# Start of the gate/up phase: placement of the second RMS row scale, the first weight sums and the operand preparation under a fixed ACT/DVE order

A Trainium2 kernel in Tile, reviewed for correctness before it was run.

## The reference

~~~python
import math
import jax, jax.numpy as jnp
from jax import lax
import numpy as np
D_MODEL = 2048
BATCH = 1
SEQ = 512
DEPTH = 1
DEC_BATCH = 1
DEC_SEQ = 64
PAST_LEN = 512
CHUNK = 64
N_HEADS = 8
HEAD_DIM = 128
ATTN_W = N_HEADS * HEAD_DIM
CONV_GROUPS = 8
CONV_CH = D_MODEL - ATTN_W
CONV_WIDTH = 3
IN_COLS = 3 * ATTN_W + 3 * CONV_CH
D_FF = ((8 * D_MODEL + 3 * 256 - 1) // (3 * 256)) * 256
QBLOCK = 128
EPS = 1e-6
kernel_name = "stick_breaking_shortconv_hybrid_stream_step"
def rmsnorm(x, g):
    xf = x.astype(jnp.float32)
    y = xf * lax.rsqrt(jnp.mean(xf * xf, axis=-1, keepdims=True) + EPS) * g.astype(jnp.float32)
    return y.astype(x.dtype)
def stick_breaking(q, k, v, q_pos, k_pos):
    z = jnp.einsum('bqhd,bkhd->bhqk', q.astype(jnp.float32), k.astype(jnp.float32)) / math.sqrt(HEAD_DIM)
    mask = (k_pos[None, :] < q_pos[:, None])[None, None]
    log_1mb = jnp.where(mask, jax.nn.log_sigmoid(-z), 0.0)
    after = lax.cumsum(log_1mb, axis=3, reverse=True) - log_1mb
    w = jnp.where(mask, jnp.exp(jax.nn.log_sigmoid(z) + after), 0.0)
    return jnp.einsum('bhqk,bkhd->bqhd', w.astype(v.dtype), v)
def stick_breaking_blocks(q, k, v, q_offset):
    B, T, H, Dh = q.shape
    k_pos = jnp.arange(k.shape[1])
    if T <= QBLOCK:
        return stick_breaking(q, k, v, q_offset + jnp.arange(T), k_pos)
    nb = T // QBLOCK
    qb = q.reshape(B, nb, QBLOCK, H, Dh).transpose(1, 0, 2, 3, 4)
    starts = q_offset + jnp.arange(nb) * QBLOCK
    out = lax.map(lambda a: stick_breaking(a[0], k, v, a[1] + jnp.arange(QBLOCK), k_pos), (qb, starts))
    return out.transpose(1, 0, 2, 3, 4).reshape(B, T, H, Dh)
def hybrid_layer(x, k_past, v_past, conv_past, g_norm1, w_in, g_q, g_k, conv_w,
                 g_attn_out, g_conv_out, w_out, g_norm2, w_gate, w_up, w_down):
    B, T, _ = x.shape
    P = k_past.shape[1]
    hn = rmsnorm(x, g_norm1)
    proj = hn @ w_in
    q, k, v, gb, gc, hc = jnp.split(proj, [ATTN_W, 2 * ATTN_W, 3 * ATTN_W,
                                           3 * ATTN_W + CONV_CH, 3 * ATTN_W + 2 * CONV_CH], axis=-1)
    q = rmsnorm(q.reshape(B, T, N_HEADS, HEAD_DIM), g_q)
    k = rmsnorm(k.reshape(B, T, N_HEADS, HEAD_DIM), g_k)
    v = v.reshape(B, T, N_HEADS, HEAD_DIM)
    k_all = jnp.concatenate([k_past.astype(k.dtype), k], axis=1)
    v_all = jnp.concatenate([v_past.astype(v.dtype), v], axis=1)
    o_attn = stick_breaking_blocks(q, k_all, v_all, P).reshape(B, T, ATTN_W)
    u = gc * hc
    padded = jnp.concatenate([conv_past.astype(u.dtype), u], axis=1)
    conv = (conv_w[0] * padded[:, 0:T] + conv_w[1] * padded[:, 1:T + 1]
            + conv_w[2] * padded[:, 2:T + 2])
    o_conv = gb * conv
    new_conv = padded[:, -(CONV_WIDTH - 1):]
    mix = jnp.concatenate([rmsnorm(o_attn, g_attn_out), rmsnorm(o_conv, g_conv_out)], axis=-1)
    x = x + mix @ w_out
    h2 = rmsnorm(x, g_norm2)
    x = x + (jax.nn.silu(h2 @ w_gate) * (h2 @ w_up)) @ w_down
    return x, k, v, new_conv
def setup_inputs(seed: int = 0) -> dict:
    key = jax.random.key(seed)
    ks = jax.random.split(key, 20)
    f32 = jnp.float32
    nrm = lambda k, shape, s: jax.random.normal(k, shape, f32) * s
    return {
        "x_prompt": nrm(ks[0], (BATCH, SEQ, D_MODEL), 1.0),
        "x_sample": nrm(ks[1], (DEC_BATCH, DEC_SEQ, D_MODEL), 1.0),
        "cache_k": nrm(ks[2], (DEPTH, DEC_BATCH, PAST_LEN, N_HEADS, HEAD_DIM), 1.0),
        "cache_v": nrm(ks[3], (DEPTH, DEC_BATCH, PAST_LEN, N_HEADS, HEAD_DIM), 1.0),
        "state_conv": nrm(ks[4], (DEPTH, DEC_BATCH, CONV_WIDTH - 1, CONV_CH), 1.0),
        "g_norm1": 1.0 + nrm(ks[5], (DEPTH, D_MODEL), 0.01),
        "w_in": nrm(ks[6], (DEPTH, D_MODEL, IN_COLS), D_MODEL ** -0.5),
        "g_q": 1.0 + nrm(ks[7], (DEPTH, HEAD_DIM), 0.01),
        "g_k": 1.0 + nrm(ks[8], (DEPTH, HEAD_DIM), 0.01),
        "conv_w": nrm(ks[9], (DEPTH, CONV_WIDTH, CONV_CH), CONV_WIDTH ** -0.5),
        "g_attn_out": 1.0 + nrm(ks[10], (DEPTH, ATTN_W), 0.01),
        "g_conv_out": 1.0 + nrm(ks[11], (DEPTH, CONV_CH), 0.01),
        "w_out": nrm(ks[12], (DEPTH, D_MODEL, D_MODEL), D_MODEL ** -0.5),
        "g_norm2": 1.0 + nrm(ks[13], (DEPTH, D_MODEL), 0.01),
        "w_gate": nrm(ks[14], (DEPTH, D_MODEL, D_FF), D_MODEL ** -0.5),
        "w_up": nrm(ks[15], (DEPTH, D_MODEL, D_FF), D_MODEL ** -0.5),
        "w_down": nrm(ks[16], (DEPTH, D_FF, D_MODEL), D_FF ** -0.5),
    }
def reference(x_prompt, x_sample, cache_k, cache_v, state_conv, g_norm1, w_in, g_q, g_k,
              conv_w, g_attn_out, g_conv_out, w_out, g_norm2, w_gate, w_up, w_down):
    yp, ys = x_prompt, x_sample
    kp_l, vp_l, cp_l, ks_l, vs_l, cs_l = [], [], [], [], [], []
    for l in range(DEPTH):
        wts = (g_norm1[l], w_in[l], g_q[l], g_k[l], conv_w[l], g_attn_out[l], g_conv_out[l],
               w_out[l], g_norm2[l], w_gate[l], w_up[l], w_down[l])
        kp0 = jnp.zeros((yp.shape[0], 0, N_HEADS, HEAD_DIM), yp.dtype)
        cp0 = jnp.zeros((yp.shape[0], CONV_WIDTH - 1, CONV_CH), yp.dtype)
        yp, kp, vp, cp = hybrid_layer(yp, kp0, kp0, cp0, *wts)
        ys, kn, vn, cn = hybrid_layer(ys, cache_k[l], cache_v[l], state_conv[l], *wts)
        kp_l.append(kp); vp_l.append(vp); cp_l.append(cp)
        ks_l.append(kn); vs_l.append(vn); cs_l.append(cn)
    k_prompt = jnp.stack(kp_l); v_prompt = jnp.stack(vp_l); conv_prompt = jnp.stack(cp_l)
    k_sample = jnp.stack(ks_l); v_sample = jnp.stack(vs_l); conv_sample = jnp.stack(cs_l)
    return (yp, ys, k_prompt, v_prompt, conv_prompt, k_sample, v_sample, conv_sample)
_drawn_inputs = setup_inputs
def setup_inputs(seed=0):
    import zlib
    import numpy as np
    out = dict(_drawn_inputs(seed))
    spreads = {}
    factors = {'g_norm1': 3.739,
     'g_q': 8.0,
     'g_k': 5.404,
     'g_attn_out': 47.129,
     'g_conv_out': 43.536,
     'g_norm2': 31.593,
     'state_conv': 3.977}
    for name, (base, spread) in spreads.items():
        noise = np.random.default_rng([zlib.crc32(name.encode()), seed]).standard_normal(out[name].shape)
        drawn = base * np.exp(spread * noise) if base else spread * noise
        out[name] = __import__('jax').numpy.asarray(drawn.astype(out[name].dtype))
    for name, factor in factors.items():
        out[name] = (out[name] * factor).astype(out[name].dtype)
    return out
~~~

## The kernel before

This version passed the check below.

Parts that the change does not touch are left out, as marked.

~~~python
import heapq
import math
from contextlib import ExitStack
import concourse.bass as bass
import concourse.tile as tile
from concourse import mybir
from concourse.masks import make_identity
from concourse._compat import with_exitstack
F32 = mybir.dt.float32
F32R = mybir.dt.float32r
AF = mybir.ActivationFunctionType
ALU = mybir.AluOpType
PSUM = bass.MemoryType.PSUM
P = 128
TP = 512
TS = 64
T = TP + TS
HALF = T // 2
HALVES = ((0, HALF), (HALF, T))
D = 2048
KD = D // P
NH = 8
AW = NH * P
NG = 8
CW = NG * P
FF = 5632
NFF = FF // P
CH = 4
EPS = 1e-6
NEG = -1.0e30
QB = TP // P
NP = KD // 2
NFP = NFF // 2
DC = D // 256
SLOTS = 7
FORMS = 7
STD = 2
DOWN = (
# ... lines 39 to 80 left out
):
# ... lines 82 to 90 left out
    const = ctx.enter_context(tc.tile_pool(name="const", bufs=1, side="left"))
    wpool = ctx.enter_context(tc.tile_pool(name="wpool", bufs=2, side="left"))
    rpool = ctx.enter_context(tc.tile_pool(name="rpool", bufs=1, side="left"))
    tmp = ctx.enter_context(tc.tile_pool(name="tmp", bufs=2, side="left"))
    lpad = ctx.enter_context(tc.tile_pool(name="lpad", bufs=1, side="left"))
    lpad.tile([P, 8], F32, name="lpad_t")
    rpad = ctx.enter_context(tc.tile_pool(name="rpad", bufs=1, side="right"))
    rpad.tile([P, 56], F32, name="rpad_t")
    acon = tc.alloc_tile_pool(name="acon", bufs=1, side="left")
# ... lines 100 to 106 left out
    ps_pj = ctx.enter_context(tc.tile_pool(name="ps_pj", bufs=3, space=PSUM))
# ... lines 108 to 119 left out
    UNITS = [(kind, fp, 0, NP) for fp in range(NFP) for kind in ("gate", "up")]
    NGU = len(UNITS)
# ... lines 122 to 125 left out
    raw_tile = {"A": wpool.tile([P, 2, 2048], F32, tag="raw", name="raw_a", bufs=1)}
# ... lines 127 to 130 left out
    def weight_split(i):
        nk, ncol = specs[i][1:]
        hi = wpool.tile([P, 2048], F32R, tag="whi", name=f"whi{i}")[:, : nk * ncol]
        lo = wpool.tile([P, 2048], F32R, tag="wlo", name=f"wlo{i}")[:, : nk * ncol]
# ... lines 135 to 169 left out
    def product(ps, whi, wlo, csl, two, nk, i):
        for k in range(nk):
            step(ps, whi, wlo, csl, two, k, nk, i)
            pipe.tick()
    def split(hi, lo, src, lo_eng=None):
        nc.scalar.copy(out=hi, in_=src)
        (lo_eng or nc.vector).tensor_tensor(out=lo, in0=src, in1=hi.bitcast(F32), op=ALU.subtract)
    def parts(name):
        t = tmp.tile([P, 2, HALF], F32R, tag="hl", name=name)
        return t[:, 0], t[:, 1]
    ident = const.tile([P, P], F32, name="ident")
    make_identity(nc, ident)
    acA = acon.tile([P, 6, P], F32, tag="ac", name="acA")
    onef = acA[:, 0, :]
    nc.vector.memset(onef, 1.0)
    oner = const.tile([P, P], F32R, name="oner")
    nc.vector.tensor_copy(oner, onef)
    neg1r = acon.tile([P, P], F32R, name="neg1r")
# ... lines 188 to 193 left out
    trir = acon.tile([P, P], F32R, name="trir")
# ... lines 195 to 206 left out
    ps_z = tc.alloc_tile_pool(name="ps_z", bufs=1, space=PSUM)
    def misc(name):
        return ps_z.tile([P, 512], F32, tag="misc", name=name, bufs=2)
# ... lines 210 to 219 left out
    g1c = const.tile([P, KD], F32, name="g1c")
    vec = const.tile([P, P], F32, name="vec")
    gqs = const.tile([P, 1], F32, name="gqs")
# ... lines 223 to 228 left out
    nhalf = const.tile([P, 5], F32, name="nhalf")
# ... lines 230 to 232 left out
    xpool = tc.alloc_tile_pool(name="xpool", bufs=1, side="right")
    xt = [xpool.tile([P, 2, 2, 2, HALF], F32R, tag=f"x{j}", name=f"x_{j}") for j in range(NP)]
# ... lines 235 to 237 left out
    apool = tc.alloc_tile_pool(name="apool", bufs=1, side="left")
    o_half = [apool.tile([P, NH // 2, T], F32, tag=tag, name=f"o_{tag}") for tag in ("oa", "ob")]
    o_attn = [o_half[h // 4][:, h % 4, :] for h in range(NH)]
    hpool = tc.alloc_tile_pool(name="hpool", bufs=1, side="left")
    vraw = hpool.tile([P, P], F32, name="vraw")
    nc.vector.memset(vraw, 0.0)
    g1raw = hpool.tile([KD, P], F32, name="g1raw")
    R1 = rpool.tile([P, T], F32, tag="R", name="R1", bufs=2)
    XCH = ((0, 1), (1, 2), (2, 4), (4, 6), (6, 8), (8, 12), (12, 16))
    SCH = ((0, 4), (4, 8), (8, 16))
    ssx = rpool.tile([P, 5, len(XCH)], F32, name="ssx")
# ... lines 249 to 252 left out
    def load_x(c):
        k0, k1 = XCH[c]
        xin[c] = hpool.tile([P, 4, (k1 - k0) * P], F32, name=f"xin{c}")
        nc.sync.dma_start(out=xin[c], in_=xp[:, k0 * P : k1 * P].rearrange("(i p) c -> p i c", p=P))
    def load_s(c):
        k0, k1 = SCH[c]
        xsn[c] = hpool.tile([TS, (k1 - k0) * P], F32, name=f"xsn{c}")
# ... lines 260 to 266 left out
    def turn_x(kt, c, k, sc, pss):
        psx = ps_z.tile([P, 512], F32, tag=f"z{kt % 3}", name=f"psx{kt}")
# ... lines 269 to 272 left out
        elif kt < KD - 1:
            st = hpool.tile([P, T], F32, tag="st", name=f"st{kt}", bufs=7)
        else:
            st = rpool.tile([P, T], F32, tag="R", name=f"st{kt}", bufs=2)
# ... lines 277 to 298 left out
    LAG = 3
    stores = []
    with tc.manual_schedule(engines={mybir.EngineType.Activation, mybir.EngineType.DVE, mybir.EngineType.SP}):
# ... lines 302 to 324 left out
        q0ps = [ps_pj.tile([P, HALF], F32, tag="pj", name="pj") for _ in HALVES]
# ... lines 326 to 361 left out
        ssr = rpool.tile([P, 5], F32, name="ssr")
        nc.vector.reduce_sum(out=ssr, in_=ssx, axis=mybir.AxisListType.X)
        nc.vector.tensor_scalar(out=ssr, in0=ssr, scalar1=1.0 / D, scalar2=EPS, op0=ALU.mult, op1=ALU.add)
        rst = rpool.tile([P, 5], F32, name="rst")
# ... lines 366 to 376 left out
    def rsqrt_mean(dst, src, n, width, ms=None, t=None):
        if ms is None:
            ms = tmp.tile([P, HALF], F32, tag="ms", name="ms", bufs=1)[:, :width]
            t = tmp.tile([P, HALF], F32, tag="t", name="t", bufs=1)[:, :width]
        y = tmp.tile([P, HALF], F32, tag="y", name="y")[:, :width]
# ... lines 382 to 392 left out
    UW = T + 4
    cpool = tc.alloc_tile_pool(name="cpool", bufs=1, reuse_waits="tile", side="left")
    cpool.tile([P, 48], F32, name="cpad_t")
    UC = 2 * (UW + 4)
    xs_out = cpool.tile([P, UC], F32R, tag="uc", name="xs_out")[:, : 4 * HALF].rearrange(
        "p (q f t) -> p q f t", q=2, f=2)
    t1 = tc.alloc_tile_pool(name="t1", bufs=1, reuse_waits="tile", side="left")
    dg = t1.tile([P, 5, P], F32, tag="vtok", name="dg")
# ... lines 401 to 405 left out
    def project(evac, banks=(None, None), defer=None, then=None):
# ... lines 407 to 409 left out
        for bank, (a, b) in zip(banks, HALVES):
            if bank:
                ps = ps_z.tile([P, 512], F32, tag=bank, name="pjz")[:, :HALF]
            else:
                ps = ps_pj.tile([P, HALF], F32, tag="pj", name="pj")
# ... lines 415 to 419 left out
    def add_squares(acc, src, first):
        if first:
            nc.scalar.activation(out=acc, in_=src, func=AF.Square)
        else:
            sq = tmp.tile([P, HALF], F32, tag="sq", name="sqm")
# ... lines 425 to 427 left out
    def put_mix(g, i, src, gcol, acc, first):
# ... lines 429 to 431 left out
        else:
            t = tmp.tile([P, 2, HALF], F32R, tag="hl", name="mx")
# ... lines 434 to 438 left out
    def head_forms():
# ... lines 440 to 447 left out
        for k in range(NH // 2):
# ... lines 449 to 468 left out
            if k == 1:
                bt["raw"] = apool.tile([P, 2048], F32, tag="oa", name="raw_c")
                assert cwanted[0] == (1, 0)
                call_columns([2])
    def group_scale(acc, dst, rows_of):
        four = cpool.tile([P, 2, 2, HALF], F32R, tag="uc", name="sqg")
        for i, (a, b) in enumerate(HALVES):
# ... lines 476 to 479 left out
            ms, t = (tmp.tile([P, HALF], F32, tag=tag, name=tag + "g") for tag in ("r", "sq"))
            rsqrt_mean(dst[:, a:b], ss, 8 * P, HALF, ms, t)
            yield rows_of
    acc_a = rpool.tile([P, T], F32, tag="R", name="acc_a", bufs=2)
# ... lines 484 to 514 left out
    def norm_evac(name, gcol, dst_f, dst_hi, dst_lo, first, after=None):
        E = t1.tile([P, T], F32, tag="E", name=f"E{name}", bufs=2)
        def rest(a, b, sh, sl):
# ... lines 518 to 521 left out
            r = tmp.tile([P, HALF], F32, tag="r", name="r")
# ... lines 523 to 529 left out
        def evac(ps, a, b):
            nc.vector.tensor_tensor(out=E[:, a:b], in0=ps, in1=R1[:, a:b], op=ALU.mult)
            sq = tmp.tile([P, HALF], F32, tag="sq", name="sq")
# ... lines 533 to 552 left out
    def attend(h, st):
        yield 15 + (9 if h == 0 else 0)
        qf, qh, ql, kf, kh, kl, kcT, cV = (st[n] for n in ("qf", "qh", "ql", "kf", "kh", "kl", "kcT", "cV"))
        z = [ps_z.tile([P, 512], F32, tag=f"z{i}", name=f"z{i}") for i in range(3)]
        zb = [z[0], z[1][:, :384], z[2][:, :256], z[2][:, 256:384]]
        pr = [t1.tile([P, (T, 384, 384)[i]], F32, tag=f"pr{i}", name=f"pr{i}") for i in range(3)]
        pb = [pr[0][:, :512], pr[1], pr[2][:, :256], pr[2][:, 256:384]]
        ph = [t1.tile([P, (T, 384, 256)[i]], F32R, tag=f"ph{i}", name=f"ph{i}") for i in range(3)]
        pl = [t1.tile([P, (T, 384, 256)[i]], F32R, tag=f"pl{i}", name=f"pl{i}") for i in range(3)]
# ... lines 562 to 570 left out
        for b in (2, 1, 0):
# ... lines 572 to 579 left out
            if b == 2:
                nc.gpsimd.tensor_tensor(out=pb[2][:, P:], in0=pb[2][:, P:], in1=pb[3], op=ALU.add)
                s1h = t1.tile([P, 256], F32R, tag="s1h", name="s1h")
                s1l = t1.tile([P, 256], F32R, tag="s1l", name="s1l")
                split(s1h, s1l, pb[2])
            if b == 1:
                nc.gpsimd.tensor_tensor(out=pb[1][:, P:], in0=pb[1][:, P:], in1=pb[2], op=ALU.add)
                s0h = t1.tile([P, 384], F32R, tag="s0h", name="s0h")
                s0l = t1.tile([P, 384], F32R, tag="s0l", name="s0l")
# ... lines 589 to 593 left out
        zc = t1.tile([P, 320], F32, tag="zc", name="zc")
        nc.scalar.copy(out=zc, in_=zs[:, TS : TS + 320])
        yield 2
        ktok = t1.tile([P, 5, P], F32, tag="ktok", name="ktok")
# ... lines 598 to 633 left out
        sp = t1.tile([P, T], F32, tag="pr0", name="sp")
        softplus(sp[:, :320], zc, sp[:, :320])
        nc.gpsimd.tensor_tensor(out=sp[:, 256:320], in0=sp[:, 256:320], in1=s01, op=ALU.mult)
        sh = t1.tile([P, T], F32R, tag="ph0", name="sph")
        sl = t1.tile([P, T], F32R, tag="pl0", name="spl")
# ... lines 639 to 650 left out
        ws = t1.tile([P, 384], F32, tag="pr1", name="ws")
# ... lines 652 to 665 left out
    def values(h, st, Ev):
        yield 5
        vtok = t1.tile([P, 5, P], F32, tag="vtok", name="vtok")
# ... lines 669 to 671 left out
        vh = t1.tile([P, 3, P], F32R, tag="vh", name="vh")
        vl = t1.tile([P, 3, P], F32R, tag="vl", name="vl")
        split(vh, vl, vtok[:, 0:3, :])
        st.update(vtok=vtok, vh=vh, vl=vl)
    def keys_cached(st, lag):
# ... lines 677 to 680 left out
        st["kcT"] = t1.tile([P, TP], F32, tag="kcT", name="kcT")
        nc.scalar.copy(out=st["kcT"], in_=kc)
    def head(h):
        st = {}
        st["cK"] = t1.tile([P, 4, P], F32, tag="cK", name="cK")
        st["cV"] = t1.tile([P, 4, P], F32, tag="cV", name="cV", bufs=2)
        nc.sync.dma_start(out=st["cK"], in_=ck[:, h, :].rearrange("(i p) d -> p i d", p=P))
        nc.sync.dma_start(out=st["cV"], in_=cv[:, h, :].rearrange("(i p) d -> p i d", p=P))
        for n in ("q", "k"):
            st[n + "f"] = t1.tile([P, T], F32, tag=n + "f", name=n + "f")
            st[n + "h"] = t1.tile([P, TP], F32R, tag=n + "h", name=n + "h")
            st[n + "l"] = t1.tile([P, TP], F32R, tag=n + "l", name=n + "l")
# ... lines 693 to 695 left out
        if h == 0:
            waiting = [(q_evac, ps, a, b) for ps, (a, b) in zip(q0ps, HALVES)]
            project(k_evac, (None, "z1"), waiting)
            row_scale()
            for evac, ps, a, b in waiting:
                evac(ps, a, b)
        else:
            project(q_evac)
            project(k_evac)
        Ev = t1.tile([P, T], F32, tag="E", name="Ev", bufs=2)
# ... lines 706 to 716 left out
    cstate = rpool.tile([P, 2, 2, NG], F32, name="cstate")
    bt = {}
    def open_b():
        pipe.flush()
        t1.release()
        bt["pool"] = bpool = tc.alloc_tile_pool(name="bpool", bufs=1, reuse_waits="tile", side="left")
        bt["stage"] = bpool.tile([P, NP, 2, HALF], F32R, tag="t3", name="hf")
        for q in (1, 2):
            load_sum(q)
        bt["acc"] = acon.tile([P, T], F32, tag="ac", name="acc_c")
        pipe.spawn(head_forms(), 2)
    def load_sum(q):
        t = bt[q] = bt["pool"].tile([P, NP, 2, HALF], F32R, tag=f"t{q}", name=f"xs_t{q}")
        nc.sync.dma_start(out=t.bitcast(F32), in_=xs_dram[q].rearrange("j f p t -> p j f t"))
    def open_units():
        cx = apool.tile([P, 1024 + UW + 2 * HALF], F32, tag="ob", name="cx")
# ... lines 733 to 735 left out
    uc = cpool.tile([P, UC], F32, tag="uc", name="uc")
# ... lines 737 to 763 left out
    def conv_group(g):
        gates = []
        def evac_gc(ps, a, b):
            t = tmp.tile([P, HALF], F32, tag="sq", name="gcr")
# ... lines 768 to 774 left out
        def evac_gb(ps, a, b):
# ... lines 776 to 779 left out
            t = tmp.tile([P, HALF], F32, tag="y", name="gbr")
# ... lines 781 to 794 left out
    CU = [x for g in range(STD, NG, 2) for x in (("u", g), ("u", g + 1), ("b", g))]
    NCU = len(CU)
# ... lines 797 to 825 left out
    def conv_prepare(n, p_):
# ... lines 827 to 849 left out
        whl = wpool.tile([P, 2, NP, P], F32R, tag=("whi", "wlo")[cturn[0] % 2], name="whl")[:, :, :m]
# ... lines 851 to 882 left out
    def conv_run(n, p_):
        st, (kind, g) = cst[n], CU[n]
        def kept(tag):
            t = tmp.tile([P, HALF], F32, tag=tag, name="part", bufs=None if tag == "r" else 1)
            nc.scalar.copy(out=t, in_=st["y"])
            return t
        def done(c, i, ps, part=None):
# ... lines 890 to 898 left out
            t = st[c, i] = tmp.tile([P, HALF], F32, tag=tag, name="cv")
# ... lines 900 to 909 left out
        if p_ == 1:
            st["y"] = ps_pj.tile([P, HALF], F32, tag="pj", name="psy")
            conv_multiply(st["y"], n, 1, True)
            st["p1"] = kept("r" if n == NCU else "ms")
        elif p_ == 2:
            x = (misc("psx3") if n in (1, NCU) else ps_z.tile([P, 512], F32, tag="z0", name="psx2"))[:, :HALF]
# ... lines 916 to 920 left out
        elif p_ == 7:
            st["w"] = ps_z.tile([P, 512], F32, tag=f"z{n % 2 + 1}", name="psw")[:, :HALF]
            conv_multiply(st["w"], n, 7, True)
        elif p_ == 5 and n == 0:
            x = misc("psx5")[:, :HALF]
            conv_multiply(x, n, 5, True)
            st["p5"] = tmp.tile([P, HALF], F32, tag="acc", name="part5", bufs=1)
            nc.scalar.copy(out=st["p5"], in_=x)
            u4 = tmp.tile([P, HALF], F32, tag="ms", name="part", bufs=1)
# ... lines 930 to 948 left out
    def open_out():
        xpool.release()
        bt["y"] = ypool = tc.alloc_tile_pool(name="ypool", bufs=1, reuse_waits="tile", side="right")
        x2t.extend(ypool.tile([P, 2, T], F32, tag=f"y{j}", name=f"x2_{j}") for j in range(NP))
        bt["m"] = tc.alloc_tile_pool(name="mpool", bufs=1, reuse_waits="tile", side="right")
        bt["mc"] = [bt["m"].tile([P, n, 2, HALF], F32R, tag=tag, name=f"mix{tag}")
                    for n, tag in ((NG, "m0"), (NG - 1, "m1"), (1, "m1z"))]
        bt["R"] = rpool.tile([P, T], F32, tag="R", name="R_c", bufs=2)
# ... lines 957 to 966 left out
    def state_out():
# ... lines 968 to 970 left out
        cst = rpool.tile([32, P], F32, name="cst")
# ... lines 972 to 980 left out
    start_mode.enter_context(tc.manual_schedule(engines={mybir.EngineType.SP}))
    for j in range(NP):
        nc.sync.dma_start(out=xt[j][:, 0, 1].bitcast(F32), in_=xs_dram[0, j].rearrange("f p t -> p f t"))
    pipe.flush()
    load_sum(3)
    open_units()
    corder = [(0, 1), (0, 2), (1, 1), (1, 2), (0, 7), (0, 6), (0, 5), (0, 3), (0, 4), (1, 6), (1, 7), (1, 5)]
    for n in range(2, len(CU)):
        if n in (NCU - 1, len(CU) - 1):
            corder += [(n, 1), (n - 1, 3), (n - 1, 4), (n, 6), (n, 7), (n, 5), (n, 2), (n, 4), (n, 3)]
        elif n == NCU:
            corder += [(n + q, p_) for a in ((1, 2), (6, 7)) for q in range(2) for p_ in a]
            corder += [(n, 5), (n + 1, 5), (n, 4), (n, 3), (n + 1, 4), (n + 1, 3)]
        elif n == NCU + 1:
            pass
        elif n == NCU + 2:
            corder += [(n, p_) for p_ in (1, 2, 6, 7, 5)]
        else:
            corder += [(n, 1), (n - 1, 3), (n - 1, 4), (n, 2), (n, 6), (n, 7), (n, 5)]
    begin = [(), (4,), (5,), (6, 7), (8,), (), (9,), (10, 11), (12,)]
    turn_mode = ExitStack()
    for k_, (n, p_) in enumerate(corder):
        if (n, p_) == (NCU - 1, 1):
            turn_mode.enter_context(tc.manual_schedule(engines={mybir.EngineType.SP}))
        if k_ == len(begin) - 1:
            start_mode.close()
        conv_run(n, p_)
        for q in begin[k_] if k_ < len(begin) else range(k_ + 4, min(k_ + 5, len(corder))):
            conv_prepare(*corder[q])
        if n == NCU - 1 and p_ in (6, 7, 4):
            q = {6: 1, 7: 2, 4: 3}[p_]
            t = bt["pool"].tile([P, NH, 2, HALF], F32R, tag=f"t{q}", name=f"forms{q}")
            for at, f in enumerate({1: (1, 2), 2: (6, 7), 3: (5, 3)}[q]):
                load_forms(t, 4 * at, f)
            if p_ == 7:
                load_forms(apool.tile([P, NH // 2, 2, HALF], F32R, tag="oa", name="forms0"), 0, 4)
        if (n, p_) == (NCU - 1, 3):
            open_out()
        if n >= NCU and p_ == (3 if n < NCU + 2 or n == len(CU) - 1 else 4):
            add_x(n - NCU)
        if k_ in (len(corder) - 10, len(corder) - 5):
            load_weight()
        if k_ == len(corder) - 4:
            split_weight(nc.vector)
    turn_mode.close()
    ypool, mpool, mc, R_c = (bt[n] for n in ("y", "m", "mc", "R"))
    def out_proj(two, R, after, ahead):
        for c in range(D // 256):
# ... lines 1029 to 1033 left out
            for n, (j, i) in enumerate(turns_):
                kt, (a, b) = 2 * c + j, HALVES[i]
                ps = ps_pj.tile([P, HALF], F32, tag="pj", name="pjo")
                product(ps, whi, wlo, slice(j * P, (j + 1) * P), two, 8, i)
                t = tmp.tile([P, HALF], F32, tag="r", name="po")
# ... lines 1039 to 1047 left out
    h2pool = tc.alloc_tile_pool(name="h2pool", bufs=1, reuse_waits="tile", side="left")
    SB = 2 * FORMS
    h2s = [h2pool.tile([P, n * SB, HALF], F32R, tag=f"s{n}", name=f"h2_s{n}") for n in (2, 1)]
    h2z = h2pool.tile([P, 3 * KD - 3 * SB, HALF], F32R, tag="z", name="h2_z")
    places = [h2s[0][:, q, :] for q in range(2 * SB)] + [h2z[:, q, :] for q in range(6)]
    places += [h2s[1][:, q, :] for q in range(SB)]
    h2a = [(places[2 * k], places[2 * k + 1]) for k in range(KD)]
    t1s = [(places[2 * k], places[2 * k + 1]) for k in range(KD, KD + NP)]
    t2pool = tc.alloc_tile_pool(name="t2pool", bufs=1, reuse_waits="tile", side="left")
    t2t = t2pool.tile([P, SB, HALF], F32R, name="t2t")
    t2z = t2pool.tile([P, 2, HALF], F32R, tag="t2z", name="t2z")
    t2s = [(t2t[:, 2 * j, :], t2t[:, 2 * j + 1, :]) for j in range(NP - 1)] + [(t2z[:, 0, :], t2z[:, 1, :])]
    spool = tc.alloc_tile_pool(name="spool", bufs=1, reuse_waits="tile", side="left")
    acc2t = spool.tile([P, NP, P], F32, tag="s1", name="acc2").rearrange("p j c -> p (j c)")
    acc2 = [acc2t[:, i * HALF : (i + 1) * HALF] for i in range(2)]
    t34 = []
    def after_b2(kt):
        j = kt // 2
        for i, (a, b) in enumerate(HALVES):
            src = x2(kt)[:, a:b]
            if i == 0 or kt % 2:
                hi, lo = parts("b22") if i else h2a[kt]
                nc.scalar.activation(out=hi, in_=src, func=AF.Copy, scale=col("g2", kt))
                nc.vector.scalar_tensor_tensor(out=lo, in0=src, scalar=col("g2", kt), in1=hi.bitcast(F32),
# ... lines 1072 to 1075 left out
            if kt == 0:
                nc.scalar.activation(out=acc2[i], in_=src, func=AF.Square)
            else:
                sq = tmp.tile([P, HALF], F32, tag="sq", name="sq2")
                nc.scalar.activation(out=sq, in_=src, func=AF.Square)
                nc.gpsimd.tensor_tensor(out=acc2[i], in0=acc2[i], in1=sq, op=ALU.add)
        if kt % 2:
            nc.sync.dma_start(out=x2_dram[kt - 1 : kt + 1].rearrange("k p t -> p k t"), in_=x2t[j])
            pipe.spawn(frame_sums(j), 2)
    def frame_sums(j):
        ev, od = x2(2 * j), x2(2 * j + 1)
        ge, go = col("g2", 2 * j), col("g2", 2 * j + 1)
        b11 = tmp.tile([P, HALF], F32, tag="ms", name="b11", bufs=1)
        b22 = tmp.tile([P, HALF], F32, tag="t", name="b22", bufs=1)
        nc.scalar.activation(out=b11, in_=ev[:, :HALF], func=AF.Copy, scale=ge)
        nc.scalar.activation(out=b22, in_=od[:, HALF:], func=AF.Copy, scale=go)
        ta = spool.tile([P, 2, HALF], F32, tag="ta", name="ta")
        t3, t4 = (h2pool.tile([P, HALF], F32, tag="hx", name=f"sum{q}", bufs=2) for q in (3, 4))
        t1, t2 = ta[:, 0], ta[:, 1]
        stt = nc.vector.scalar_tensor_tensor
        stt(out=t3, in0=ev[:, HALF:], scalar=ge, in1=b22, op0=ALU.mult, op1=ALU.subtract)
        stt(out=t1, in0=ev[:, HALF:], scalar=ge, in1=b11, op0=ALU.mult, op1=ALU.subtract)
        nc.vector.tensor_tensor(out=t2, in0=b22, in1=t1, op=ALU.subtract)
        stt(out=t4, in0=od[:, :HALF], scalar=go, in1=t2, op0=ALU.mult, op1=ALU.subtract)
        yield 6
        t34.append(ypool.tile([P, 2, 2, HALF], F32R, tag=f"y{j}", name=f"t34_{j}"))
        split(t34[j][:, 0, 0, :], t34[j][:, 0, 1, :], t3)
        split(*t2s[j], t2)
        yield 6
        split(*t1s[j], t1)
        split(t34[j][:, 1, 0, :], t34[j][:, 1, 1, :], t4)
    gates = {}
    hid = {}
    spare = []
    def put_form(fp, n, src):
        if fp == NFP - 1 and n > 3:
            t = spare.pop(0)()
        else:
            t = tmp.tile([P, 2, HALF], F32R, tag="hl", name="form")
        split(t[:, 0], t[:, 1], src)
        q = nc.gpsimd if fp == NFP - 1 else nc.sync
        q.dma_start(out=hid_dram[fp][2 * n - 2 : 2 * n].rearrange("f p t -> p f t"), in_=t.bitcast(F32))
    def put_forms(fp, c, i):
# ... lines 1119 to 1148 left out
        if "t1" not in h and (0, 0) in h and (0, 1) in h:
            h["t1"] = h[0, 0]
            both(h[0, 1], h[0, 0], h["t1"])
            put_form(fp, 5, h["t1"])
        if "t2" not in h and "t1" in h and (1, 1) in h:
            both(h[0, 1], h[1, 1], h[0, 1])
            put_form(fp, 7, h[0, 1])
            h["t2"] = h[1, 1]
            both(h[1, 1], h["t1"], h["t2"])
            put_form(fp, 6, h["t2"])
        if "t2" in h and (1, 0) in h:
            both(h[1, 0], h["t2"], h[1, 0])
            put_form(fp, 4, h[1, 0])
            del hid[fp]
    def finish(kind, fp, c, i, ps, part=None):
        a, b = HALVES[i]
        if kind == "gate":
            s = gates[c, i] = tmp.tile([P, HALF], F32, tag="r" if i else "y", name="gs")
        else:
            s = tmp.tile([P, HALF], F32, tag="sq", name="ut") if c == i else h2pool.tile([P, HALF], F32, tag="hx", name="ux", bufs=2)
        if part is None:
            nc.vector.tensor_tensor(out=s, in0=ps, in1=R2[:, a:b], op=ALU.mult)
        else:
            nc.vector.tensor_tensor(out=s, in0=ps, in1=part, op=ALU.add)
            nc.vector.tensor_tensor(out=s, in0=s, in1=R2[:, a:b], op=ALU.mult)
        if kind == "gate":
            nc.scalar.activation(out=s, in_=s, func=AF.Silu)
# ... lines 1176 to 1181 left out
    wanted = [(0, 0), (1, 0), (0, 1), (1, 1)] + [(n, c) for n in range(2, NGU) for c in range(2)]
    wanted += [(n, None) for n in range(NGU, len(UNITS))]
    def room(n, c):
        if c is not None:
            return [h for h in free if h == ("AB"[c], n % 2)]
        if UNITS[n][3] <= 4:
            lone = [h for h in free if (h[0], 1 - h[1]) not in free]
            return (lone or free)[-1:]
# ... lines 1190 to 1192 left out
    def load_columns(gone=(), one=False):
        free.extend(gone)
        while wanted and room(*wanted[0]) and (one or not hold):
            n, c = wanted.pop(0)
            one = False
            kind, i, a, m = UNITS[n]
            w = {"gate": w_gate, "up": w_up, "down": w_down}[kind]
            halves = room(n, c)
            for h in halves:
                free.remove(h)
            t = raw_tile[halves[0][0]]
            t = t[:, halves[0][1], :] if len(halves) == 1 else t.rearrange("p h e -> p (h e)")
            wide_ = P if c is not None else 2 * P
            c0 = 2 * i * P + (c or 0) * P
# ... lines 1207 to 1216 left out
    def frames(n, p_):
        kind, _, a, m = UNITS[n]
        if kind == "down":
            return [(slots[a + j][p_ - 1][:, 0, :], slots[a + j][p_ - 1][:, 1, :]) for j in range(m)]
# ... lines 1221 to 1229 left out
    NU = len(UNITS)
    order = [(0, 1), (0, 2), (1, 1), (1, 2), (0, 7), (0, 6), (0, 5), (0, 3), (0, 4), (1, 6), (1, 7), (1, 5)]
    for n in range(1, NU):
        if n == NGU - 2:
            order += [(n + 1, 1), (n + 1, 2), (n, 3), (n + 1, 6), (n + 1, 7), (n + 1, 5), (n, 4)]
            continue
        if n == NGU - 1:
            order += [(n, 3), (n, 4), (n + 1, 1), (n + 1, 2), (n + 1, 6), (n + 1, 7), (n + 1, 5)]
            continue
        if n + 1 < NU:
            order.append((n + 1, 1))
        order += [(n, 3), (n, 4)] if n + 1 < NU else [(n, 4), (n, 3)]
        if n + 1 < NU:
            order += [(n + 1, p_) for p_ in (2, 6, 7, 5)]
    unit = {}
    operand = {}
    slot_turn = [0]
    def weight_sums(n):
        st, m, tt = unit[n], UNITS[n][3], nc.vector.tensor_tensor
        st["a21"], st["a22"] = (region[n, 1][0][:, :, q, :] for q in range(2))
        st["s1"] = spool.tile([P, NP, P], F32, tag="s1", name="s1")[:, :m]
# ... lines 1251 to 1259 left out
    def prepare(n, p_):
        st = unit.setdefault(n, {"summed": -1})
        m = UNITS[n][3]
        if p_ == 1:
            st["a11"], st["a12"] = (region[n, 0][0][:, :, q, :] for q in range(2))
        if p_ == 7 and n == 0:
            one_sum(n)
            one_sum(n)
        if p_ == 6:
            while st["summed"] != 6:
                one_sum(n)
        if p_ == 3:
            while st["summed"] != 3:
                one_sum(n)
        src = {1: "a11", 2: "a12", 3: "a12", 4: "a22", 5: "s1", 6: "a11", 7: "a21"}[p_]
        slot_turn[0] += 1
        whl = wpool.tile([P, 2, NP, P], F32R, tag=("whi", "wlo")[slot_turn[0] % 2], name="whl")[:, :, :m]
        split(whl[:, 0], whl[:, 1], st[src])
        operand[n, p_] = whl
        if n >= NGU:
            if p_ == 1:
                summing.append(n)
            if summing and p_ != 2:
                k = summing[0]
                if unit[k]["summed"] != 6 or p_ == 6:
                    one_sum(k)
                if unit[k]["summed"] == 3:
                    summing.pop(0)
        if p_ in (3, 4):
            st["gone"] = st.get("gone", 0) + 1
            if n < NGU:
                load_columns(region.pop((n, p_ - 3))[1])
            elif st["gone"] == 2:
                load_columns(region.pop((n, 0))[1])
    def one_sum(n):
        st = unit[n]
        if "sums" not in st:
            st["sums"] = weight_sums(n)
        st["summed"] = next(st["sums"]) or 0
    def multiply(ps, n, p_, start):
        whl, xs_ = operand.pop((n, p_)), frames(n, p_)
        for j, (xh, xl) in enumerate(xs_):
            for q, (w_, x_) in enumerate(((0, xh), (1, xh), (0, xl))):
                mm(ps, whl[:, w_, j, :], x_, start=(start and j == 0 and q == 0),
                   stop=(j == len(xs_) - 1 and q == 2), skip_group_check=True)
            pipe.tick()
    def run(n, p_):
        st = unit[n]
        kind, fp = UNITS[n][:2]
        def kept(tag):
            t = tmp.tile([P, HALF], F32, tag=tag, name="part", bufs=1)
            nc.scalar.copy(out=t, in_=st["y"])
            return t
        def done(c, i, ps, part=None):
            if kind != "down":
                finish(kind, fp, c, i, ps, part)
            elif n in last:
                store_y(n, c, i)
        def add(c, i, ps, part=None):
            if kind != "down":
                return
            if n in first:
                if part is not None:
                    nc.vector.tensor_tensor(out=acc[fp, c, i], in0=ps, in1=part, op=ALU.add)
                else:
                    nc.scalar.copy(out=acc[fp, c, i], in_=ps)
                return
            if ps is not None:
                nc.vector.tensor_tensor(out=acc[fp, c, i], in0=ps, in1=acc[fp, c, i], op=ALU.add)
            if part is not None:
                nc.gpsimd.tensor_tensor(out=acc[fp, c, i], in0=acc[fp, c, i], in1=part, op=ALU.add)
        if kind == "down" and p_ == 1 and n in first:
            take_blocks(fp)
        later = n not in first
        if p_ == 1:
            st["y"] = ps_pj.tile([P, HALF], F32, tag="pj", name="psy")
            multiply(st["y"], n, 1, True)
            st["p1"] = kept("ms" if n else "acc")
        elif p_ == 2:
            x = misc("psx3")[:, :HALF] if n == 1 else ps_z.tile([P, 512], F32, tag="z0", name="psx2")[:, :HALF]
            multiply(x, n, 2, True)
            if n == 0:
                row_scale2()
            add(0, 0, x, st["p1"])
            done(0, 0, x, st["p1"])
        elif p_ == 6:
            multiply(st["y"], n, 6, False)
            st["u2"] = kept("ms" if n == NGU - 1 else "t")
            if later:
                add(1, 0, None, st["u2"])
        elif p_ == 7:
            st["w"] = ps_z.tile([P, 512], F32, tag=f"z{n % 2 + 1}", name="psw")[:, :HALF]
            multiply(st["w"], n, 7, True)
            if later:
                add(1, 1, st["w"])
        elif p_ == 5 and n == 0:
            x = misc("psx5")[:, :HALF]
            multiply(x, n, 5, True)
            st["p5"] = tmp.tile([P, HALF], F32, tag="acc", name="part5", bufs=1)
            nc.scalar.copy(out=st["p5"], in_=x)
            u4 = tmp.tile([P, HALF], F32, tag="ms", name="part", bufs=1)
            nc.gpsimd.tensor_tensor(out=u4, in0=st["p5"], in1=st["u2"], op=ALU.add)
            done(1, 1, st["w"], u4)
        elif p_ == 5:
            multiply(st["y"], n, 5, False)
            u4 = kept("acc")
            add(1, 1, None if later else st["w"], u4)
            done(1, 1, st["w"], u4)
        elif p_ == 3:
            multiply(st["y"], n, 3, False)
            add(0, 1, st["y"])
            done(0, 1, st["y"], st.get("p5"))
        else:
            multiply(st["w"], n, 4, False)
            add(1, 0, st["w"], None if later else st["u2"])
            done(1, 0, st["w"], st["u2"])
    visits = {d: [n for n in range(NGU, NU) if UNITS[n][1] == d] for d in range(DC)}
    first, last = {v[0] for v in visits.values()}, {v[-1] for v in visits.values()}
    residual = {}
    for d, v in visits.items():
        n = next(a for a, b in zip(v, v[1:]) if a >= NGU + 10 and b >= a + 4)
        residual.setdefault(n + 1, []).append(d)
    acc = {}
    both, one = {}, {}
    down = {}
    turn = [0]
    def take_blocks(d):
# ... lines 1387 to 1391 left out
        elif d < 3:
            t = None if d == 1 else ypool.tile([P, 4, HALF], F32, tag=f"y{NP - 1}", name=f"acc{d}")
            two = down["t"] if d == 1 else [t[:, 0:2, :], t[:, 2:4, :]]
        elif d < 6:
            four = [pool.tile([P, HALF], F32, tag=tag, name=f"acc{d}", bufs=2)
                    for pool, tag in (((tmp, "y"), (tmp, "r")) if d == 4 else ((tmp, "sq"), (h2pool, "hx")))
                    for _ in range(2)]
            for q, ap in enumerate(four):
                acc[d, q // 2, q % 2] = ap
            return
        else:
            pool, tag = (tmp, "hl") if d == 6 else (rpool, "R")
            two = [pool.tile([P, 2, HALF], F32, tag=tag, name=f"acc{d}", bufs=2) for _ in range(2)]
# ... lines 1405 to 1408 left out
    def spare_block(name):
        if name in down:
            return
        if name == "t":
            down["t"] = [pool.tile([P, 2, HALF], F32, tag=tag, name=f"acc_{tag}")
                         for pool, tag in ((t2pool, "t2z"), (mpool, "m1z"))]
        else:
            pool, n, tag = {"z": (h2pool, 6, "z"), "ax": (spool, 2, "ta")}[name]
            down[name] = pool.tile([P, n, HALF], F32, tag=tag, name=f"acc_{name}")
    def spare_tile(name, q):
# ... lines 1419 to 1421 left out
    for name, q in (("t", 0), ("t", 1), ("ax", 0), ("z", 2)):
        spare.append(lambda name=name, q=q: spare_tile(name, q))
    def add_residual(d):
        for c in range(2):
            for i, (a, b) in enumerate(HALVES):
                nc.gpsimd.dma_start(out=acc[d, c, i], in_=x2_dram[2 * d + c][:, a:b], accum_op=ALU.add)
    def load_pair(p):
        q = p % SLOTS
        if q in (3, 6):
# ... lines 1431 to 1434 left out
            return
        t = {2: t2t, 4: h2s[1], 5: late["b22"][0]}.get(q, h2s[0])
        at = SB if q == 1 else 0
        t = t[:, at : at + SB, :]
        slots[p] = [t[:, 2 * f : 2 * f + 2, :] for f in range(FORMS)]
        nc.sync.dma_start(out=t.bitcast(F32), in_=hid_dram[p].rearrange("f p t -> p f t"))
    def store_y(n, c, i):
        d = UNITS[n][1]
        src, cs, f0 = acc[d, c, i], slice((2 * d + c) * P, (2 * d + c + 1) * P), HALVES[i][0]
        r = HALF - 2 * P
# ... lines 1445 to 1454 left out
        if lone:
            rest = src[:, 2 * P :], f0 + 2 * P
        elif (d, c) in one:
            rest = both[d, c].rearrange("p i t -> p (i t)")[:, 2 * P : 2 * P + 2 * r], 2 * P
        one[d, c] = i
        def work():
            yield 4 if quick else 9
            po = misc("pot")[:, : 3 * P]
            for q in range(2):
                nc.tensor.transpose(po[:, q * P : (q + 1) * P], src[:, k0 + q * P : k0 + (q + 1) * P], ident)
# ... lines 1465 to 1480 left out
            if rest:
                put(rest[1], obs[:nr], nc.scalar if quick else nc.sync)
        pipe.spawn(work())
    turned = {(NGU - 1, 2): (0, 1), (NGU - 1, 6): (2, "w"), (NGU - 1, 7): (3, "w"), (NGU - 1, 5): (4,), (NGU - 1, 3): (5,)}
    PACE = 24
    pairs = []
    since = 0
    mode = ExitStack()
    AHEAD = 4
    def mix_two(k, i):
        t, k = (mc[0], k) if i == 0 else (mc[1], k) if k < NG - 1 else (mc[2], 0)
        return t[:, k, 0, :], t[:, k, 1, :]
    def ahead():
        load_columns([("A", 0), ("A", 1)])
        for k_ in range(2):
            prepare(*order[k_])
    out_proj(mix_two, R_c, after_b2, ahead)
    late["raw"] = mpool.tile([P, 2 * NP * HALF], F32, tag="m0", name="raw_b")
    raw_tile["B"] = late["raw"][:, :4096].rearrange("p (h e) -> p h e", h=2)
    load_columns([("B", 0), ("B", 1)])
    late["b22"] = [mpool.tile([P, n, HALF], F32R, tag=tag, name=f"b22{tag}") for n, tag in ((SB, "m1"), (2, "m1z"))]
    R2 = rpool.tile([P, T], F32, tag="R", name="R2", bufs=2)
    parts2 = []
    for i in range(2):
        sh, sl = parts("sq2")
        split(sh, sl, acc2[i])
        parts2.append((sh, sl))
    def row_scale2():
        for i, (a, b) in enumerate(HALVES):
            ss = channel_sums(*parts2[i], a, b, "ss2")
            rsqrt_mean(R2[:, a:b], ss, D, HALF)
    for k_ in range(2, AHEAD):
        prepare(*order[k_])
    for k_, (n, p_) in enumerate(order):
        if (n, p_) == (NGU - 1, 1):
            hold.append(True)
            mode.enter_context(tc.manual_schedule(engines={mybir.EngineType.Activation, mybir.EngineType.DVE,
                                                           mybir.EngineType.SP, mybir.EngineType.Pool}))
        run(n, p_)
        if k_ + AHEAD < len(order):
            prepare(*order[k_ + AHEAD])
        if k_ == 2:
            for t, j0, j1 in zip(late["b22"], (1, 0), (NP, 1)):
                nc.sync.dma_start(out=t.bitcast(F32), in_=b22_dram[j0:j1].rearrange("j f p t -> p (j f) t"))
        for p in turned.get((n, p_), ()):
            if p == "w":
                load_columns(one=True)
            else:
                load_pair(p)
        if (n, p_) == (NGU - 1, 4):
            pairs.append(6)
            since = -16
            hold.clear()
            load_columns()
        if n >= NGU:
            pairs += calls[n - NGU] if p_ == 4 else ()
            since += UNITS[n][3]
            if pairs and since >= PACE:
                load_pair(pairs.pop(0))
                since = 0
        if p_ == 2:
            for d in residual.get(n, ()):
                add_residual(d)
    assert not pairs
    pipe.flush()
    mode.close()
    mpool.release()
    ypool.release()
    spool.release()
    t2pool.release()
    ps_z.release()
    h2pool.release()
_INS = ["x_prompt", "x_sample", "cache_k", "cache_v", "state_conv", "g_norm1", "w_in", "g_q", "g_k", "conv_w",
        "g_attn_out", "g_conv_out", "w_out", "g_norm2", "w_gate", "w_up", "w_down"]
_OUTS = [((1, 512, 2048), "float32"), ((1, 64, 2048), "float32"),
         ((1, 1, 512, 8, 128), "float32"), ((1, 1, 512, 8, 128), "float32"), ((1, 1, 2, 1024), "float32"),
         ((1, 1, 64, 8, 128), "float32"), ((1, 1, 64, 8, 128), "float32"), ((1, 1, 2, 1024), "float32")]
def kernel(**inputs):
    import numpy as _np
    import concourse.bacc as _bacc
    import concourse.tile as _tile
    from concourse import mybir as _mybir
    from concourse.bass_utils import run_bass_kernel_spmd as _run
    nc = _bacc.Bacc("TRN2", target_bir_lowering=False, num_devices=1, dynamic_dma_scratch_size=1024)
    arrays, args = {}, []
    for name in _INS:
        a = _np.ascontiguousarray(inputs[name])
        arrays[f"in_{name}_dram"] = a
        args.append(nc.dram_tensor(f"in_{name}_dram", a.shape, _mybir.dt.from_np(a.dtype), kind="ExternalInput").ap())
    for i, (shape, dtype) in enumerate(_OUTS):
        dt = _mybir.dt.from_np(_np.dtype(dtype))
        args.append(nc.dram_tensor(f"out_{i}_dram", shape, dt, kind="ExternalOutput").ap())
    with _tile.TileContext(nc) as tc:
        tile_hybrid_stream_step(tc, *args)
    r = _run(nc, [arrays], core_ids=[0])
    return tuple(r.results[0][f"out_{i}_dram"] for i in range(len(_OUTS)))
~~~

## The change

The change keeps TensorE busy across the seam between the output projection and the gate/up products. The row scale `R2` is now computed after product (0,7). The two early results that need it, from units 0 and 1, stay in PSUM banks `z0` and `z2` and are finished together from `waiting`. The first weight sums, the split of the accumulated squares and the first operand splits follow an explicit table, `begin2`, with ScalarE and VectorE held to program order. The last frame sums also finish a little sooner.

~~~diff
--- before.py
+++ after.py
@@ -1096,13 +1096,13 @@
         stt(out=t3, in0=ev[:, HALF:], scalar=ge, in1=b22, op0=ALU.mult, op1=ALU.subtract)
         stt(out=t1, in0=ev[:, HALF:], scalar=ge, in1=b11, op0=ALU.mult, op1=ALU.subtract)
         nc.vector.tensor_tensor(out=t2, in0=b22, in1=t1, op=ALU.subtract)
         stt(out=t4, in0=od[:, :HALF], scalar=go, in1=t2, op0=ALU.mult, op1=ALU.subtract)
-        yield 6
+        yield 6 if j < NP - 1 else 4
         t34.append(ypool.tile([P, 2, 2, HALF], F32R, tag=f"y{j}", name=f"t34_{j}"))
         split(t34[j][:, 0, 0, :], t34[j][:, 0, 1, :], t3)
         split(*t2s[j], t2)
-        yield 6
+        yield 6 if j < NP - 1 else 4
         split(*t1s[j], t1)
         split(t34[j][:, 1, 0, :], t34[j][:, 1, 1, :], t4)
     gates = {}
     hid = {}
@@ -1261,11 +1261,8 @@
         st = unit.setdefault(n, {"summed": -1})
         m = UNITS[n][3]
         if p_ == 1:
             st["a11"], st["a12"] = (region[n, 0][0][:, :, q, :] for q in range(2))
-        if p_ == 7 and n == 0:
-            one_sum(n)
-            one_sum(n)
         if p_ == 6:
             while st["summed"] != 6:
                 one_sum(n)
         if p_ == 3:
@@ -1335,12 +1332,13 @@
             st["y"] = ps_pj.tile([P, HALF], F32, tag="pj", name="psy")
             multiply(st["y"], n, 1, True)
             st["p1"] = kept("ms" if n else "acc")
         elif p_ == 2:
-            x = misc("psx3")[:, :HALF] if n == 1 else ps_z.tile([P, 512], F32, tag="z0", name="psx2")[:, :HALF]
+            x = ps_z.tile([P, 512], F32, tag="z2" if n == 1 else "z0", name="psx2")[:, :HALF]
             multiply(x, n, 2, True)
-            if n == 0:
-                row_scale2()
+            if n < 2:
+                waiting.append((n, x, st["p1"]))
+                return
             add(0, 0, x, st["p1"])
             done(0, 0, x, st["p1"])
         elif p_ == 6:
             multiply(st["y"], n, 6, False)
@@ -1349,8 +1347,12 @@
                 add(1, 0, None, st["u2"])
         elif p_ == 7:
             st["w"] = ps_z.tile([P, 512], F32, tag=f"z{n % 2 + 1}", name="psw")[:, :HALF]
             multiply(st["w"], n, 7, True)
+            if n == 0:
+                row_scale2()
+                for k, x, part in waiting:
+                    finish(*UNITS[k][:2], 0, 0, x, part)
             if later:
                 add(1, 1, st["w"])
         elif p_ == 5 and n == 0:
             x = misc("psx5")[:, :HALF]
@@ -1480,8 +1482,9 @@
                 put(f0 + k0 + P, ob[:, 1, :])
             if rest:
                 put(rest[1], obs[:nr], nc.scalar if quick else nc.sync)
         pipe.spawn(work())
+    waiting = []
     turned = {(NGU - 1, 2): (0, 1), (NGU - 1, 6): (2, "w"), (NGU - 1, 7): (3, "w"), (NGU - 1, 5): (4,), (NGU - 1, 3): (5,)}
     PACE = 24
     pairs = []
     since = 0
@@ -1500,26 +1503,38 @@
     load_columns([("B", 0), ("B", 1)])
     late["b22"] = [mpool.tile([P, n, HALF], F32R, tag=tag, name=f"b22{tag}") for n, tag in ((SB, "m1"), (2, "m1z"))]
     R2 = rpool.tile([P, T], F32, tag="R", name="R2", bufs=2)
     parts2 = []
-    for i in range(2):
-        sh, sl = parts("sq2")
-        split(sh, sl, acc2[i])
-        parts2.append((sh, sl))
+    def split_squares():
+        for i in range(2):
+            sh, sl = parts("sq2")
+            split(sh, sl, acc2[i])
+            parts2.append((sh, sl))
     def row_scale2():
         for i, (a, b) in enumerate(HALVES):
             ss = channel_sums(*parts2[i], a, b, "ss2")
-            rsqrt_mean(R2[:, a:b], ss, D, HALF)
+            ms, t = (h2pool.tile([P, HALF], F32, tag="hx", name=n, bufs=2) for n in ("ms2", "t2"))
+            rsqrt_mean(R2[:, a:b], ss, D, HALF, ms, t)
+    hand = ExitStack()
+    hand.enter_context(tc.manual_schedule(engines={mybir.EngineType.Activation, mybir.EngineType.DVE}))
     for k_ in range(2, AHEAD):
         prepare(*order[k_])
+    begin2 = {0: ("sum", "sum"), 1: (4, "sum", "squares", 5), 2: (6,), 3: (7,), 4: (8,), 5: (9,), 6: (10,)}
     for k_, (n, p_) in enumerate(order):
+        if k_ == 5:
+            hand.close()
         if (n, p_) == (NGU - 1, 1):
             hold.append(True)
             mode.enter_context(tc.manual_schedule(engines={mybir.EngineType.Activation, mybir.EngineType.DVE,
                                                            mybir.EngineType.SP, mybir.EngineType.Pool}))
         run(n, p_)
-        if k_ + AHEAD < len(order):
-            prepare(*order[k_ + AHEAD])
+        for q in begin2.get(k_, (k_ + AHEAD,) if k_ + AHEAD < len(order) else ()):
+            if q == "sum":
+                one_sum(0)
+            elif q == "squares":
+                split_squares()
+            else:
+                prepare(*order[q])
         if k_ == 2:
             for t, j0, j1 in zip(late["b22"], (1, 0), (NP, 1)):
                 nc.sync.dma_start(out=t.bitcast(F32), in_=b22_dram[j0:j1].rearrange("j f p t -> p (j f) t"))
         for p in turned.get((n, p_), ()):
~~~

## The check

The check is the build for the chip, then a run in the instruction-level simulator with its race detector on. The run must end, and the outputs must be finite and agree with the reference within bounds. The ways it can end:

A. it passes
B. a data race: two accesses to the same memory (SBUF, PSUM or DRAM) that nothing orders, a PSUM bank conflict among them
C. a semaphore race: a wait that different increments can meet, or an increment or clear that is not ordered with a wait and can change what the wait sees
D. deadlock or hang: instructions wait on each other for ever, whether the build finds the cycle, the simulator stops, or the run times out
E. NaN or inf turns up in an output or on the way
F. wrong values: finite, but they differ from the reference by more than the check allows
G. a read of memory that was never written or still holds another tile's data, or an access out of bounds
H. the build refuses the kernel: no space, an operand or instruction that the hardware rules do not allow, or a check of the builder such as low-precision accumulation
I. the chip stops the program with an error

## The review, before the run

**Slot of `spool` tag "s1" (highest risk).** The pool is opened with `bufs=1`. Two tiles use the tag:
- `acc2t = spool.tile([P, NP, P], F32, tag="s1", name="acc2")` holds the sums of squares.
- `st["s1"] = spool.tile([P, NP, P], F32, tag="s1", name="s1")` in `weight_sums` holds S1 of unit 0.

Tile gives S1 the slot at its first write, after every accessor of `acc2` is done. The last accessors are the two `split(sh, sl, acc2[i])` calls. Each is a ScalarE copy and a VectorE subtract, both reading `acc2`.

Before the change those splits came ahead of every `one_sum`. Now `begin2 = {0: ("sum", "sum"), 1: (4, "sum", "squares", 5), ...}` calls `one_sum(0)` three times before `split_squares()`.

The body of `weight_sums` is partly hidden, but the operand table fixes it fairly well:
- Product 5 reads `s1`, product 6 reads `a11` and product 7 reads `a21`. These are the in-place Winograd sums S1, S2 and S3.
- S1 = A21+A22 has to be made before A21 and A11 are both overwritten.
- The old code ran two sums before preparing product 7, then continued until 6 was reported. The natural order is therefore S1, S3, S2, S4, with S1 written in the first call, on VectorE (`tt` is `nc.vector.tensor_tensor`).

In the default mode the scheduler could lift the ready splits over the blocked sum. Here it may not. `hand.enter_context(tc.manual_schedule(engines={Activation, DVE}))` is open from before `prepare(2)` until `k_ == 5`. VectorE order is then:
1. S1 into `s1`, which waits for the release of `acc2`.
2. S3.
3. The low half of `prepare(*order[4])`.
4. S2.
5. The subtracts that read `acc2`.

Item 1 waits for item 5 on the same in-order engine. ScalarE closes a second cycle. Its copy of `a21` for (0,7) precedes its copies of `acc2`; that first copy waits for S3, which sits behind S1. One slot, two live tiles, and no other slot to take. The build should report this as a slot deadlock.

**Weight operand slots.** `whi` and `wlo` have two slots each, four in all. Operands 4 and 5 are prepared after `run` of 0 and 1. The alternation and order of `slot_turn` are unchanged. Safe.

**`summed` count.** Three sums should reach 6, so the `while` for (0,6) adds none, and (0,3) takes the fourth. No exhausted generator.

**PSUM.** `z0` holds unit 0's product 2, `z2` holds unit 1's, and `z1` holds `st["w"]` of unit 0. The next `z2` user is (1,7) at index 10, after the finishes at index 4. Three `pj`, three `z` and two `misc` tiles make eight banks.

**Tags `ms`, `acc`, `t`.** `p1` of unit 1 holds `ms` through index 4, so `row_scale2` now takes `hx` tiles instead. `u4` takes `ms` at index 6, after the release. `p1` of unit 0 frees `acc` before `p5`.

**Tag `hx`.** Two slots serve four tiles in pairs, each pair done before the next. The last `frame_sums` ends after about ten ticks, long before index 4 at eight ticks per product.

**Tag `hl`.** `parts2` holds both slots until the channel sums. `put_form` first needs one in the finish loop, after those matmuls have been issued. Safe.

**`R2`.** It is written by `row_scale2` before the loop over `waiting`, and every other `finish` comes later. `finish(*UNITS[k][:2], 0, 0, x, part)` matches its signature.

**Numerics.** The same sums and products are taken. Only their order in time changes.

Least trust: the "sum" entries ahead of "squares" in `begin2`, with `acc2` and `s1` in one slot.

A 7%, B 2%, C 1%, D 82%, E 1%, F 2%, G 3%, H 2%, I 0%.

Forecast: D.

## The result

The version deadlocked.

~~~text
DeadlockException: Deadlock detected!
Tile s1_10657 (needed by I-10658, InstTensorTensor from kernel.py::1251) is waiting for a slot of tag 's1' (without tag= or offset=, a tile's tag is its name) of pool 'spool' (bufs=1); all of that tag's slots are held by acc2_9335.
If the tiles on a line above must be live at the same time, raise bufs= for their tag or give some of them another tag.
  line 1588, in kernel: with _tile.TileContext(nc) as tc:
~~~

## The repair

A later version passed the same check. Against the failing version:

~~~diff
--- before.py
+++ after.py
@@ -1241,18 +1241,28 @@
         order += [(n, 3), (n, 4)] if n + 1 < NU else [(n, 4), (n, 3)]
         if n + 1 < NU:
             order += [(n + 1, p_) for p_ in (2, 6, 7, 5)]
     unit = {}
     operand = {}
     slot_turn = [0]
     def weight_sums(n):
         st, m, tt = unit[n], UNITS[n][3], nc.vector.tensor_tensor
         st["a21"], st["a22"] = (region[n, 1][0][:, :, q, :] for q in range(2))
+        if n == 0:
+            tt(out=st["a21"], in0=st["a21"], in1=st["a11"], op=ALU.subtract)
+            yield
+            st["s1"] = spool.tile([P, NP, P], F32, tag="s1", name="s1")
+            tt(out=st["s1"], in0=st["a21"], in1=st["a22"], op=ALU.add)
+            yield 6
+            tt(out=st["a11"], in0=st["s1"], in1=st["a11"], op=ALU.add)
+            yield 5
+            tt(out=st["a12"], in0=st["a12"], in1=st["s1"], op=ALU.subtract)
+            yield 3
         st["s1"] = spool.tile([P, NP, P], F32, tag="s1", name="s1")[:, :m]
         tt(out=st["s1"], in0=st["a21"], in1=st["a22"], op=ALU.add)
         yield
         tt(out=st["a21"], in0=st["a21"], in1=st["a11"], op=ALU.subtract)
         yield
         tt(out=st["a11"], in0=st["s1"], in1=st["a11"], op=ALU.subtract)
         yield 6
         tt(out=st["a12"], in0=st["a12"], in1=st["a11"], op=ALU.subtract)
         yield 3
@@ -1262,19 +1272,23 @@
         m = UNITS[n][3]
         if p_ == 1:
             st["a11"], st["a12"] = (region[n, 0][0][:, :, q, :] for q in range(2))
         if p_ == 6:
             while st["summed"] != 6:
                 one_sum(n)
         if p_ == 3:
             while st["summed"] != 3:
                 one_sum(n)
-        src = {1: "a11", 2: "a12", 3: "a12", 4: "a22", 5: "s1", 6: "a11", 7: "a21"}[p_]
+        if p_ == 5 and n == 0:
+            while st["summed"] != 5:
+                one_sum(n)
+        six, five = ("a11", "s1") if n else ("s1", "a11")
+        src = {1: "a11", 2: "a12", 3: "a12", 4: "a22", 5: five, 6: six, 7: "a21"}[p_]
         slot_turn[0] += 1
         whl = wpool.tile([P, 2, NP, P], F32R, tag=("whi", "wlo")[slot_turn[0] % 2], name="whl")[:, :, :m]
         split(whl[:, 0], whl[:, 1], st[src])
         operand[n, p_] = whl
         if n >= NGU:
             if p_ == 1:
                 summing.append(n)
             if summing and p_ != 2:
                 k = summing[0]
@@ -1512,19 +1526,19 @@
     def row_scale2():
         for i, (a, b) in enumerate(HALVES):
             ss = channel_sums(*parts2[i], a, b, "ss2")
             ms, t = (h2pool.tile([P, HALF], F32, tag="hx", name=n, bufs=2) for n in ("ms2", "t2"))
             rsqrt_mean(R2[:, a:b], ss, D, HALF, ms, t)
     hand = ExitStack()
     hand.enter_context(tc.manual_schedule(engines={mybir.EngineType.Activation, mybir.EngineType.DVE}))
     for k_ in range(2, AHEAD):
         prepare(*order[k_])
-    begin2 = {0: ("sum", "sum"), 1: (4, "sum", "squares", 5), 2: (6,), 3: (7,), 4: (8,), 5: (9,), 6: (10,)}
+    begin2 = {0: ("sum",), 1: (4, "squares", "sum", 5), 2: (6,), 3: (7,), 4: (8,), 5: (9,), 6: (10,)}
     for k_, (n, p_) in enumerate(order):
         if k_ == 5:
             hand.close()
         if (n, p_) == (NGU - 1, 1):
             hold.append(True)
             mode.enter_context(tc.manual_schedule(engines={mybir.EngineType.Activation, mybir.EngineType.DVE,
                                                            mybir.EngineType.SP, mybir.EngineType.Pool}))
         run(n, p_)
         for q in begin2.get(k_, (k_ + AHEAD,) if k_ + AHEAD < len(order) else ()):
~~~

## Which parts matter

Each of these was run through the same check:

- only the part of the repair at lines 1250 to 1250 (from `st["s1"] = spool.tile([P, NP, P], F32, tag="s1", name="s1")[:, :m]`) of the failing version: deadlocked, as before
- only the part of the repair at lines 1271 to 1271 (from `src = {1: "a11", 2: "a12", 3: "a12", 4: "a22", 5: "s1", 6: "a11", 7: "`) of the failing version: was refused by the build ("StopIteration:  /   line 1593, in kernel: tile_hybrid_stream_step(tc, *args) /   line 1540, in tile_hybrid_stream_step: prepare(*order[q])")
- only the part of the repair at lines 1521 to 1521 (from `begin2 = {0: ("sum", "sum"), 1: (4, "sum", "squares", 5), 2: (6,), 3: `) of the failing version: deadlocked, as before
- the repair without its part at lines 1250 to 1250 (from `st["s1"] = spool.tile([P, NP, P], F32, tag="s1", name="s1")[:, :m]`) of the failing version: was refused by the build ("StopIteration:  /   line 1593, in kernel: tile_hybrid_stream_step(tc, *args) /   line 1540, in tile_hybrid_stream_step: prepare(*order[q])")
- the repair without its part at lines 1271 to 1271 (from `src = {1: "a11", 2: "a12", 3: "a12", 4: "a22", 5: "s1", 6: "a11", 7: "`) of the failing version: gave wrong values ("output 0 (1, 512, 2048): relative error 5.761e-01 (under 2e-2 is asked for); farthest at (0, 320, 45): -3557.947265625 for -598.1043701171875 / output 1 (1, 64, 2048): relative error 7.301e-01 (under 2e-2 is asked for); farthest at (0, 1, 326): -3228.8701171875 for -344.3262634277344 / output 2 (1, 1, 512, 8, 128): relative error 8.269e-07 (under 2e-2 is asked for); farthest at (0, 0, 29, 6, 53): -21.931102752685547 for -21.931150436401367")
- the repair without its part at lines 1521 to 1521 (from `begin2 = {0: ("sum", "sum"), 1: (4, "sum", "squares", 5), 2: (6,), 3: `) of the failing version: was refused by the build ("StopIteration:  /   line 1603, in kernel: tile_hybrid_stream_step(tc, *args) /   line 1550, in tile_hybrid_stream_step: prepare(*order[q])")

## Why

**The lines.** Two tiles share tag "s1" of `spool`, which has one slot:
- `acc2t = spool.tile([P, NP, P], F32, tag="s1", name="acc2")`
- in `weight_sums`, `st["s1"] = spool.tile([P, NP, P], F32, tag="s1", name="s1")[:, :m]`

The first write of the second tile is line 1251, `tt(out=st["s1"], in0=st["a21"], in1=st["a22"], op=ALU.add)`, on VectorE. It is the first step of the generator, and the message names it. Tiles of one tag are first written in code order, so the `s1` that follows `acc2` belongs to unit 0.

**Code order.** `begin2 = {0: ("sum", "sum"), 1: (4, "sum", "squares", 5), ...}` fixes it:
- The waiter is line 1251. The first "sum" at `k_` = 0 calls it.
- The holder is `acc2`. Its last four readers are the two `split(sh, sl, acc2[i])` calls under "squares" at `k_` = 1. Each is a ScalarE copy and a VectorE subtract.

So line 1251 precedes these four reads, which must finish before the slot is free. The `hand` schedule holds ScalarE and VectorE to program order until `k_ == 5`. The VectorE subtracts therefore cannot pass line 1251, and line 1251 waits for them.

ScalarE is caught too. Its copy of `a21` for product (0,7) needs `a21 - a11`, which follows line 1251 on VectorE, and its copies of `acc2` come after that.

Before the change, the splits stood ahead of every `one_sum` in code, and this fixed order was absent.

**The repair.** Two parts together remove the deadlock:
- Line 1250: for unit 0 the generator starts with `a21 - a11`, in place, which needs no slot. The second step writes `s1`.
- Line 1521: only one "sum" is left at `k_` = 0, and at `k_` = 1 "squares" stands before "sum".

Now the splits read `acc2` before `s1` is first written. The runs show that both are needed:
- With line 1521 alone, the one early sum is still the write to `s1`: deadlock.
- With line 1250 alone, the second early sum writes `s1` ahead of "squares": deadlock.
- With both but without line 1271, the build completes and the run ends with wrong values, so the deadlock is gone.

**Line 1271** has no part in the deadlock. It matches the operands to the new algebra. The second step gives `s1` = (A21 − A11) + A22, which product 6 needs. The third gives `a11` = `s1` + A11 = A21 + A22, which product 5 needs.

Without the swap, product 6 of unit 0 multiplies the raw `a11` and product 5 multiplies the wrong sum. The run shows relative errors of 5.761e-01 and 7.301e-01 on outputs 0 and 1.

The new `while st["summed"] != 5` is in the same part. The old generator sets `summed` to 0, 0, 6, 3 and never 5, so the loop exhausts it. That is the `StopIteration` of line 1271 alone and of the repair without line 1250.

Without line 1521, the third early sum already reports 5. The wait for 6 at (0,6) then runs past the unit-0 steps into the general ones, and the wait for 5 at (0,5) exhausts the generator.

This cures the fault. The slot is handed over in an order that the engines can follow, and the whole check passes with `hand` still in place. The repair leaves alone the shorter yields in `frame_sums`, `waiting`, the move of product 2 to `z2` and the `hx` tiles.

**Not settled.** No run shows the failing version without `hand`, with "squares" ahead of the first sum, or with a second slot or another tag for `s1`.

## On a chip

The build stopped with `DeadlockException` at the exit of the `TileContext`, so no program reached a chip. If this order were forced on the engines with waits, it would hang there too: VectorE's queue is strict FIFO (the Trainium skill, "PSUM — Partial Sum Buffer"), and the add at its head would wait for subtracts behind it. That is reasoning from the code and that page, not run.

## The review in hindsight

The forecast was right in letter and place. The deciding step was to read the pool's tags: it noticed that `acc2` and `s1` share tag "s1" with one slot, then laid the entries of `begin2` out as VectorE's order and found "Item 1 waits for item 5 on the same in-order engine".

`weight_sums` was partly left out, so the review inferred the order S1, S3, S2, S4, with `s1` written in the first call, from the operand table and the old calls. The repair's context lines show exactly that order. Its count that three sums reach 6 and a fourth serves (0,3) also matches the yields printed there.

The remark that in the default mode "the scheduler could lift the ready splits over the blocked sum" was not put to a run. The forecast does not depend on it. No real flaw shows.

## What to carry to other kernels

When work moves earlier under a fixed engine order, list for each allocation it first writes the tile that last held that tag's slot, and check that this tile's last reader comes earlier in code on every engine held to order. With one slot, a first write ahead of the old tile's reads on the same in-order engine is a deadlock. If the cure reorders in-place sums, recheck which buffer holds which sum and which progress values the waiting loops expect: here part of the repair gave wrong values, and other parts exhausted the generator.
